# Trunk of four gated feed-forward steps, RWKV mixing, convolution and final norm

A Trainium2 kernel in Tile, and a series of changes to it. Each change is traced through the code, then its result is given.

`trunk` walks the steps of `PROG`, and `Net` records their instructions as `Op` objects in `Sched`, with their dependencies on earlier ops. Projections split weights and activations into a high and a low F32R half and add three matmuls per block into a PSUM tile of tag `"b"`; weights stream in through `wfetch`, and activations live in 76 SBUF slots of tag `"s"`. `order` then simulates the engines' clocks and places, one per trip, a ready op that `fits` the free slots of every tag. It may also put warming matmuls in front of a tensor op, which stand as `None` in `out`. `emit` issues that list in order, and the framework adds the semaphores and gives each tile its slot at its first write.

## The inputs

The reference program's inputs, by name, type and shape:

~~~text
x: float32 [1, 512, 1024]
norm_gains: float32 [2, 3, 1024]
ffn_w_gate: float32 [2, 2, 1024, 2816]
ffn_w_up: float32 [2, 2, 1024, 2816]
ffn_w_down: float32 [2, 2, 2816, 1024]
rwkv_mu: float32 [1, 6, 1024]
rwkv_w_rkv: float32 [1, 3, 1024, 1024]
rwkv_w0: float32 [1, 1024]
rwkv_w1: float32 [1, 1024, 64]
rwkv_w2: float32 [1, 64, 1024]
rwkv_a0: float32 [1, 1024]
rwkv_a1: float32 [1, 1024, 64]
rwkv_a2: float32 [1, 64, 1024]
rwkv_g1: float32 [1, 1024, 160]
rwkv_g2: float32 [1, 160, 1024]
rwkv_k_k: float32 [1, 1024]
rwkv_k_a: float32 [1, 1024]
rwkv_r_k: float32 [1, 16, 64]
rwkv_ln_gain: float32 [1, 1024]
rwkv_ln_bias: float32 [1, 1024]
rwkv_w_out: float32 [1, 1024, 1024]
conv_w_in: float32 [1, 1024, 2048]
conv_b_in: float32 [1, 2048]
conv_dw: float32 [1, 31, 1024]
conv_dw_b: float32 [1, 1024]
conv_ln_gain: float32 [1, 1024]
conv_ln_bias: float32 [1, 1024]
conv_w_out: float32 [1, 1024, 1024]
conv_b_out: float32 [1, 1024]
final_norm: float32 [1024]
~~~

## The kernel

This version passes the check below. Parts that the changes do not touch are left out, as marked.

~~~python
import heapq
import math
from contextlib import ExitStack
import numpy as np
import concourse.bass as bass
import concourse.bacc as bacc
import concourse.tile as tile
from concourse import mybir
from concourse.bass_utils import run_bass_kernel_spmd
F32 = mybir.dt.float32
F32R = mybir.dt.float32r
I32 = mybir.dt.int32
AF = mybir.ActivationFunctionType
ALU = mybir.AluOpType
P = 128
T = 512
D = 1024
NB = D // P
F = 2816
FB = F // P
GRP = 11
WT = 8
CH = 64
NC = T // CH
TB = T // P
H = T // 2
HB = TB // 2
GL = 80
CW = 31
RMS_EPS = 1e-6
LN_EPS = 1e-5
GN_EPS = 64e-5
L2_EPS = 1e-12
DEC = math.exp(-0.5)
SLOT = 520
NSLOT = 76
WB = 2
YW = 6
LOOK = 60
AHEAD = 3
VECS = ["g0", "g1", "g2", "g3", "g4", "g5", "fin",
        "mu0", "mu1", "mu2", "mu3", "mu4", "mu5",
        "w0", "a0", "kk", "ka", "rk", "lng", "lnb",
        "cba", "cbg", "dwb", "clg", "clb", "cbo"]
VIX = {n: i for i, n in enumerate(VECS)}
LEVELS = [16, 32]
TAPS = [(22, 9)] * 4 + [(12, 7)] * 4
HJ = 11
DEFER = 0
DKIND = ("v", "w")
WG = [(0, 8)]
ORDER = """K(0,1,2,3)+X("lora")+X("mr")+W2(0,1)+R(0,1)+A(0)+W2(2,3)+R(2,3)+A(1)
+K(4,5)+W2(4,5)+R(4,5)+K(6,7)+W2(6,7)+R(6,7)+X("g1")+X("mv")+V(0,1)
+B(0)+V(2,3)+A(2)+B(1)+V(4,5)+A(3)+B(2)+V(6,7)+A(4)+B(3)+A(5)+W(0,(0,8))+X("prep",1,0)
+B(4)+F(2)+A(6)+B(5)+F(2)+A(7)+B(6)+F(2)+B(7)""".replace("\n", "")
def cols(h):
    return slice(0, T) if h == 2 else slice(h * H, h * H + H)
def program():
    def gu(f, js, h=2):
        return [("gu", f, j, h) for j in js]
    def dn(f, js, last, h=2):
        return [("dn", f, tuple(js), m, h, last) for m in range(NB)]
    def ffn(f, j0=0):
        g = GRP if j0 < GRP else FB
        out = gu(f, range(j0, g)) + dn(f, range(g), g == FB)
        if g < FB:
            out += gu(f, range(g, FB)) + dn(f, range(g, FB), True)
        return out
    fill = gu(1, range(HJ), 0)
    K = lambda *ps: [("k", p) for p in ps]
    R = lambda *ps: [("r", p) for p in ps]
    V = lambda *ps: [("v", p) for p in ps]
    W2 = lambda *ps: [("w2", p) for p in ps]
    A = lambda u: [("a", u)]
    B = lambda u: [("b", u)]
    W = lambda h, g: [("w", h, m, g) for m in range(NB)]
    F = lambda n: [fill.pop(0) for _ in range(min(n, len(fill)))]
# ... lines 78 to 84 left out
PROG = program()
def constants():
    i = np.arange(CH)
    s, t = i[:, None], i[None, :]
    two = lambda m: np.concatenate([m, m], 0).astype(np.float32)
    parts = {}
    parts["ones"] = np.ones((P, P), np.float32)
    parts["ident"] = np.eye(P, dtype=np.float32)
    parts["bones"] = np.kron(np.eye(2), np.ones((CH, CH))).astype(np.float32)
    for h in range(2):
# ... lines 95 to 99 left out
    parts["gm"] = two(np.concatenate([strict, incl], 1))
    parts["id16"] = np.broadcast_to(np.eye(16).reshape(1, 256), (P, 256)).astype(np.float32)
    for b in LEVELS:
        parts[f"m{b}"] = two((s // (2 * b) == t // (2 * b)) & (s // b > t // b))
    parts["reset"] = np.broadcast_to((np.arange(T) % CH != 0), (P, T)).astype(np.float32)
    parts["sel"] = np.kron(np.eye(2), np.ones((CH, 1))).astype(np.float32)
    offs, o = {}, 0
    for k, v in parts.items():
        offs[k] = (o, o + v.shape[1])
        o += v.shape[1]
    return offs, np.concatenate(list(parts.values()), 1).astype(np.float32)
COFF, CARR = constants()
class Op:
    __slots__ = ("i", "engs", "meth", "args", "kw", "touch", "cost", "need", "succ", "ready",
                 "end", "eng", "aset", "rows", "bulk", "key")
SIGSET = {"Sigmoid": 1, "Tanh": 2, "Exp": 3, "Silu": 4}
class Sched:
    LAT = 0.2
    WINDOW = 1500
    TICK = 10.24 / 3
    WARM = 3072
    SMALL = 350
    MARG = 1.05
    FORCE = 2
    EARLY = 2
    def __init__(self, tc):
        self.tc = tc
        self.nc = tc.nc
        self.ops = []
        self.extra = []
        self.defer = 0
        self.warmer, self.warm0 = None, 0
        self.hist = {}
        self.cap = {}
        self.tiles = {}
        self.vector = _Rec(self, "vector")
        self.scalar = _Rec(self, "scalar")
        self.gpsimd = _Rec(self, "gpsimd")
        self.tensor = _Rec(self, "tensor")
        self.sync = _Rec(self, "sync")
        self.both = _Rec(self, "vector", "gpsimd")
        self.copier = _Rec(self, "scalar", "vector")
    def tile(self, pool, shape, dtype, name, tag, bufs):
        t = pool.tile(shape, dtype, name=name, tag=tag, bufs=bufs)
        self.cap[tag] = bufs
        self.tiles[t.tensor.name] = tag
        return t
    @staticmethod
    def box(ap):
        dims = [tuple(d) for d in ap.ap]
        off = ap.offset
        name = ap.tensor.name
        if ap.space == bass.MemoryType.DRAM:
            return name, 0, 1, off, off + sum((n - 1) * s for s, n in dims) + 1
        ps, pn = dims[0]
        p0 = off // ps if ps else 0
        f0 = off - p0 * ps
        if ap.space == bass.MemoryType.PSUM:
            return name, p0, p0 + pn, 0, T
        return name, p0, p0 + pn, f0, f0 + sum((n - 1) * s for s, n in dims[1:]) + 1
    def after(self, eng, ap, n=1):
        self.extra.append([eng, ap, n])
    def add(self, engs, meth, args, kw):
        op = Op()
        op.i = len(self.ops)
        op.engs, op.meth, op.args, op.kw = engs, meth, args, kw
        op.need, op.succ, op.ready, op.end, op.eng = 0, [], 0.0, None, None
        op.aset, op.rows, op.bulk = None, 0.0, False
        op.key = (op.i + (self.defer if engs[0] == "tensor" else 0), op.i)
        aps = [a for a in args if isinstance(a, bass.AP)]
# ... lines 170 to 173 left out
        if engs[0] == "tensor":
            op.bulk = args[1].dtype == F32R
            op.rows = n * (1 if op.bulk or meth == "transpose" else 2) * args[1].ap[0][1] / P
        op.cost = {e: self.price(e, meth, args, kw, aps, n) for e in engs}
        if meth == "activation":
# ... lines 179 to 181 left out
        for k, ap in enumerate(aps):
# ... lines 183 to 188 left out
            for e in h:
                o, w, a0, a1, b0, b1 = e
                if a0 < p1 and p0 < a1 and b0 < f1 and f0 < b1:
                    if (w or wr) and o is not op:
                        deps.add(o.i)
                    if wr and p0 <= a0 and a1 <= p1 and f0 <= b0 and b1 <= f1:
                        continue
                keep.append(e)
            keep.append((op, wr, p0, p1, f0, f1))
            self.hist[name] = keep
        for x in self.extra:
            if x[0] != engs[0]:
                continue
            x[2] -= 1
            name, p0, p1, f0, f1 = self.box(x[1])
            for o, w, a0, a1, b0, b1 in self.hist[name]:
                if w and a0 < p1 and p0 < a1 and b0 < f1 and f0 < b1 and o is not op:
                    deps.add(o.i)
        self.extra = [x for x in self.extra if x[2]]
        for d in deps:
            self.ops[d].succ.append(op)
        op.need = len(deps)
        self.ops.append(op)
    @staticmethod
    def lag(a, b):
        if b == "tensor":
            return 0.0 if a == "tensor" else 0.26
        if a == "tensor":
            return 0.2
        return 0.1 if a == b == "gpsimd" else 0.14
    def price(self, e, meth, args, kw, aps, n):
# ... lines 220 to 222 left out
        if e == "tensor":
            lhs = args[1]
            k, m = lhs.ap[0][1], lhs.ap[1][1]
            if lhs.dtype == F32R:
                return max(0.107, n * 0.4219e-3)
            if meth == "transpose":
                return 0.109
            full = max(0.2, n * 1.676e-3)
            return full if m > 64 else max(0.08, n * 0.95e-3)
        psum = any(a.space == bass.MemoryType.PSUM for a in aps)
        if e == "vector":
            if meth == "tensor_scalar" and not psum:
                return 0.115 + n * 0.9e-3 if n >= CH else 0.08
            fast = meth == "tensor_copy" and not psum
            ptr = sum(1 for a in aps[1:] if a.ap[0][1] >= CH and a.ap[1][1] == 1 and len(a.ap) == 2)
            return (66 + n * (0.5 if fast else 1.0)) / 960 + (0.06 if ptr and n >= CH else 0)
        if e == "scalar":
            ptr = sum(1 for a in aps[2:])
# ... lines 241 to 245 left out
        if meth == "tensor_scalar":
            return 0.14 + n * 5.2e-3
        return 0.11 + n * (2.23e-3 if len([a for a in aps if a.ap[1:]]) > 2 else 1.1e-3)
    def order(self):
        ops = self.ops
        users = {}
        for op in ops:
            for t in op.touch:
                users.setdefault(t, []).append(op.i)
        left = {t: len(u) for t, u in users.items()}
        ev = {}
        for t, u in users.items():
            ev.setdefault(self.tiles[t], []).append((u[0], 1, t))
            ev[self.tiles[t]].append((u[-1], -1, t))
        for l in ev.values():
            l.sort(key=lambda v: (v[0], -v[1]))
        evpos = {g: 0 for g in ev}
        live, free_at = {g: 0 for g in ev}, {g: [0.0] * self.cap[g] for g in ev}
        state = {t: 0 for t in users}
        win, act, warm = 0, 0.0, False
        clock = {"vector": 0.0, "scalar": 0.0, "gpsimd": 0.0, "tensor": 0.0, "sync": 0.0}
        dma = [0.0]
        aset = [None]
        ready = {e: [] for e in clock}
        ready["bulk"] = []
        done = [False] * len(ops)
        front = 0
        for op in ops:
            if op.need == 0:
                for e in op.engs:
                    heapq.heappush(ready[e], op.key)
        out = []
        def fits(op):
            new = {}
            for t in op.touch:
                if state[t] == 0:
                    new.setdefault(self.tiles[t], []).append(t)
            when = 0.0
            for g, ts in new.items():
                k = live[g] + len(ts)
                if k > self.cap[g]:
                    return None
                when = max(when, sorted(free_at[g])[len(ts) - 1])
                if op.i == front:
                    continue
                cnt = k
                l = ev[g]
                j = evpos[g]
                while j < len(l) and (l[j][0] < front and state[l[j][2]] == 2):
                    j += 1
                evpos[g] = j
                skip = set(ts)
                while j < len(l) and l[j][0] < op.i:
                    i, d, t = l[j]
                    j += 1
                    if t in skip:
                        continue
                    if d > 0:
                        if state[t] == 0:
                            cnt += 1
                            if cnt > self.cap[g]:
                                return None
                    elif state[t] != 2:
                        cnt -= 1
            return when
        total = len(ops)
        while front < total:
            best = None
            for e, h in ready.items():
                if e == "bulk":
                    continue
                tmp, cand, n = [], None, 0
                while h and n < LOOK:
                    k = heapq.heappop(h)
                    i = k[1]
                    if done[i]:
                        continue
                    tmp.append(k)
                    n += 1
                    op = ops[i]
                    if i > front + self.WINDOW:
                        continue
                    if len(op.engs) > 1:
                        o = [x for x in op.engs if x != e][0]
                        if max(clock[o], op.ready) + op.cost[o] < max(clock[e], op.ready) + op.cost[e]:
                            continue
                    w = fits(op)
                    if w is None:
                        continue
                    st = max(clock[e], op.ready, w)
                    if cand is None or st < cand[0] - 1e-9:
                        cand = (st, i)
                    if st <= clock[e] + 1e-9:
                        break
                for k in tmp:
                    heapq.heappush(h, k)
                if cand and (best is None or cand < best[:2]):
                    best = (cand[0], cand[1], e)
            if best is None:
                f = ops[front]
                raise RuntimeError(f"cannot place {f.meth} {f.touch} {live} {f.need} {[t for t in state if state[t] == 1]}")
            st, i, e = best
            op = ops[i]
            if e == "tensor" and not op.bulk and st <= clock[e] + 0.3:
                rest = (win + 1) * self.TICK - st
                low = 0 < rest and act + self.SMALL * rest < self.WARM * self.MARG
                h = ready["bulk"]
                while low and h:
                    kj = heapq.heappop(h)
                    j = kj[1]
                    if done[j]:
                        continue
                    o = ops[j]
                    w = fits(o)
                    if w is not None and max(o.ready, w) <= st + 0.05:
                        st = max(clock[e], o.ready, w)
                        i, op = j, o
                    else:
                        heapq.heappush(h, kj)
                    break
            if e == "tensor" and self.warmer and ops[self.warm0].end is not None:
                while live["b"] < self.cap["b"]:
                    t = clock[e]
                    while t >= (win + 1) * self.TICK:
                        warm, act, win = act >= self.WARM, 0.0, win + 1
                    if sorted(free_at["b"])[0] > t:
                        break
                    wc = 0.216 if warm else 0.432
                    rest = (win + 1) * self.TICK - t
                    n = math.ceil((self.WARM * 1.01 - act) / T)
                    if n <= 0 or rest < n * wc:
                        break
                    last = rest < (n + self.EARLY) * wc and n <= self.FORCE and not op.bulk
                    if st - t < wc and not last:
                        break
                    act += T
                    clock[e] = t + wc
                    k = free_at["b"].index(min(free_at["b"]))
                    free_at["b"][k] = clock[e] + self.LAT
                    st = max(st, clock[e])
                    out.append(None)
            c = op.cost[e]
            if e == "tensor":
                while st >= (win + 1) * self.TICK:
                    warm, act, win = act >= self.WARM, 0.0, win + 1
                c *= 1 if warm else 2
                rest = (win + 1) * self.TICK - st
                f = min(1.0, rest / c)
                act += f * op.rows
                if f < 1:
                    warm, act, win = act >= self.WARM, (1 - f) * op.rows, win + 1
            if op.meth == "dma_start":
                clock[e] = st + (0.06 if e == "sync" else 0.09)
                if e == "sync":
                    dma[0] = max(dma[0], st) + c
                    op.end = dma[0] + 2.3
                else:
                    op.end = st + c
            else:
                if op.aset and op.aset != aset[0]:
                    if not (op.aset == 2 and aset[0]):
                        c += 1.3
                        aset[0] = op.aset
                op.end = st + c
                clock[e] = op.end
            op.eng = e
            done[i] = True
            out.append(op)
            while front < total and done[front]:
                front += 1
            for t in op.touch:
                g = self.tiles[t]
                if state[t] == 0:
                    state[t] = 1
                    live[g] += 1
                    free_at[g].remove(min(free_at[g]))
                left[t] -= 1
                if left[t] == 0:
                    state[t] = 2
                    live[g] -= 1
                    free_at[g].append(op.end + self.LAT)
            for s in op.succ:
                s.need -= 1
                s.ready = max(s.ready, op.end + self.lag(e, s.engs[0]))
                if s.need == 0:
                    for x in s.engs:
                        heapq.heappush(ready[x], s.key)
                    if s.bulk:
                        heapq.heappush(ready["bulk"], s.key)
        self.span = max(clock.values())
        return out
    def emit(self):
        for op in self.order():
            if op is None:
                self.tc.keep_in_program_order(self.warmer())
                continue
            m = op.meth
            eng = getattr(self.nc, op.eng)
            if m == "copy":
                m = "copy" if op.eng == "scalar" else "tensor_copy"
            self.tc.keep_in_program_order(getattr(eng, m)(*op.args, **op.kw))
class _Rec:
    def __init__(self, s, *engs):
        self.s, self.engs = s, engs
    def __getattr__(self, meth):
        return lambda *a, **k: self.s.add(self.engs, meth, a, k)
class Net:
    def __init__(self, ctx, tc, xT, wst, cvec, cst, dwv, outT):
        self.tc = tc
        self.s = Sched(tc)
        self.nc = nc = self.s
        self.wst = wst
        self.outT = outT
        self.dwv = dwv
        ep = ctx.enter_context
        self.cp = ep(tc.tile_pool(name="cp", bufs=1))
        self.wp = ep(tc.tile_pool(name="wp", bufs=WB))
        self.sp = ep(tc.tile_pool(name="sp", bufs=NSLOT))
        self.ms = ep(tc.tile_pool(name="ms", bufs=2))
        self.ps = ep(tc.tile_pool(name="ps", bufs=6, space=bass.MemoryType.PSUM))
        self.dp = ep(tc.tile_pool(name="dp", bufs=1, space=bass.MemoryType.DRAM))
        self.vec = self.cp.tile([P, len(VECS), NB], F32, name="vec")
        nc.sync.dma_start(self.vec, cvec)
        self.x = []
        for b in range(NB):
            t = self.slot(f"x{b}")
            nc.sync.dma_start(t, xT[:, b])
            self.x.append(t)
        self.cst = self.cp.tile([P, cst.shape[1]], F32, name="cst")
        nc.sync.dma_start(self.cst, cst)
        self.wtiles = {}
        self.wnext = 0
        self.wpos = 0
        self.leng = nc.vector
        self.cnt = 0
        self.idr = self.cp.tile([P, P], F32R, name="idr")
        nc.scalar.copy(self.idr, self.c("ident"))
        self.s.warmer, self.s.warm0 = self.warm, len(self.s.ops) - 1
        self.sq, self.rs, self.fs = {}, {}, {}
    def c(self, name):
        a, b = COFF[name]
        return self.cst[:, a:b]
    def slot(self, name, dt=F32, n=T):
        t = self.s.tile(self.sp, [P, SLOT], dt, name, "s", NSLOT)
        return t[:, :n]
    def v(self, name, b):
        return self.vec[:, VIX[name], b:b + 1]
    def psum(self, name):
        return self.s.tile(self.ps, [P, T], F32, name, "b", 6)
    def warm(self):
        self.cnt += 1
        t = self.ps.tile([P, T], F32, name=f"warm{self.cnt}", tag="b", bufs=6)
        rhs = self.idr.unsqueeze(1).broadcast_to([P, T // P, P])
        return self.tc.nc.tensor.matmul(t.rearrange("p (a b) -> p a b", b=P), self.idr, rhs,
                                        start=True, stop=True)
    def wfetch(self):
        i = self.wnext
        nc = self.nc
        self.wnext += 1
        raw = self.s.tile(self.wp, [P, WT, P], F32, f"wr{i}", "wr", 3)
        nc.sync.dma_start(raw, self.wst[i])
        h = self.s.tile(self.wp, [P, WT, P], F32R, f"wh{i}", "wh", WB)
        l = self.s.tile(self.wp, [P, WT, P], F32R, f"wl{i}", "wl", WB)
        nc.scalar.copy(h, raw)
        self.leng.tensor_tensor(l, raw, h.bitcast(F32), ALU.subtract)
        self.wtiles[i] = (h, l)
    def wblk(self):
        i, j = divmod(self.wpos, WT)
        self.wpos += 1
        while self.wnext <= i + 1 and self.wnext < self.wst.shape[0]:
            self.wfetch()
        h, l = self.wtiles[i]
        return h[:, j, :], l[:, j, :]
    def mmw(self, ps, wh, wl, xh, xl, start, stop):
        mm = self.nc.tensor.matmul
        mm(ps, wh, xh, start=start, stop=False)
        mm(ps, wh, xl, start=False, stop=False)
        mm(ps, wl, xh, start=False, stop=stop)
    def mm3(self, ps, xh, xl, start, stop):
        wh, wl = self.wblk()
        self.mmw(ps, wh, wl, xh, xl, start, stop)
    def proj(self, ps, acts):
        n = len(acts)
        for kb in range(n):
            self.mm3(ps, *acts[kb], kb == 0, kb == n - 1)
    def split(self, src, name, eng=None, out=None):
        nc = self.nc
        h, l = out or (self.slot(name + "h", F32R), self.slot(name + "l", F32R))
        nc.scalar.copy(h, src)
        (eng or nc.vector).tensor_tensor(l, src, h.bitcast(F32), ALU.subtract)
        return h, l
    def pair(self, out, lhs, rhs, start, stop):
        for h in range(2):
            sl = slice(CH * h, CH * h + CH)
            self.nc.tensor.matmul(out[sl], lhs[sl], rhs[sl], start=start, stop=stop)
    def turn(self, out, src):
        for t in range(TB):
            sl = slice(t * P, t * P + P)
            self.nc.tensor.transpose(out[:, sl], src[:, sl], self.c("ident"))
    def scratch(self, name):
        t = self.dp.tile([P, 2400], F32, name=name)
        view = lambda off, ap: bass.AP(tensor=t.tensor, offset=off, ap=ap)
        cs = CH * T + CH
        whole = [view(i * 4 * cs, [[T, P], [cs, n], [1, CH]]) for i, n in ((0, NC), (0, 4), (1, 4))]
        return whole + [view(h * CH * T, [[16 * T + 16, 32], [T, 16], [1, 16]]) for h in range(2)]
    def rsqrt(self, y, v, n):
        nc = self.nc
        self.cnt += 1
        y0 = self.s.tile(self.ms, [P, 64], I32, f"rq{self.cnt}", "rq", 2)[:, :n]
        a = self.s.tile(self.ms, [P, 64], F32, f"ra{self.cnt}", "ra", 2)[:, :n]
        nc.vector.tensor_scalar(y0, v.bitcast(I32), -0.5, 1597463007.0, ALU.mult, ALU.add)
        src = y0.bitcast(F32)
        for _ in range(3):
            nc.vector.tensor_tensor(a, src, src, ALU.mult)
            nc.vector.scalar_tensor_tensor(a, a, -0.5, v, ALU.mult, ALU.mult)
            nc.vector.scalar_tensor_tensor(y, a, 1.5, src, ALU.add, ALU.mult)
            src = y
    def prep_block(self, b, gname, nm, h, l, cs):
        nc = self.nc
        nc.scalar.mul(h, self.x[b][:, cs], self.v(gname, b))
        nc.vector.scalar_tensor_tensor(l, self.x[b][:, cs], self.v(gname, b), h.bitcast(F32),
                                       ALU.mult, ALU.subtract)
        return h, l
    def prep_full(self, gname, nm):
        return [self.prep_block(b, gname, nm, self.slot(f"{nm}h{b}", F32R),
                                self.slot(f"{nm}l{b}", F32R), cols(2)) for b in range(NB)]
    def prep_half(self, gname, nm, h):
        out = []
        for b in range(NB):
            if b % 2 == 0:
                th, tl = (self.slot(f"{nm}{x}{h}_{b}", F32R) for x in "hl")
            c = cols(b % 2)
            out.append(self.prep_block(b, gname, nm, th[:, c], tl[:, c], cols(h)))
        return out
    def sq_block(self, b, nm, h=2):
        nc = self.nc
        c = cols(h)
        if b == 0:
            if nm not in self.sq:
                self.sq[nm] = self.slot(f"{nm}sq")
            nc.scalar.activation(self.sq[nm][:, c], self.x[b][:, c], AF.Square)
        else:
            s = self.slot(f"{nm}sq{b}_{h}")[:, c]
            nc.scalar.activation(s, self.x[b][:, c], AF.Square)
            nc.gpsimd.tensor_tensor(self.sq[nm][:, c], self.sq[nm][:, c], s, ALU.add)
    def rstd(self, nm, h=2):
        nc = self.nc
        ts = range(*cols(h).indices(T))[::P]
        n = len(ts)
        if nm not in self.rs:
            self.rs[nm] = self.slot(nm + "rs")
        ps = self.psum(f"{nm}st{h}")
        for i, t in enumerate(ts):
            nc.tensor.matmul(ps[:, i:i + 1], self.sq[nm][:, t:t + P],
                             self.c("ones")[:, 0:1], start=True, stop=True)
        m = self.s.tile(self.ms, [P, TB], F32, f"{nm}ms{h}", "rm", 2)[:, :n]
        y = self.s.tile(self.ms, [P, TB], F32, f"{nm}ry{h}", "ry", 2)[:, :n]
# ... lines 603 to 605 left out
    def bcast(self, m, y, nm, r):
        nc = self.nc
        n = m.shape[1]
        self.rsqrt(y, m, n)
        bc = self.psum(nm + "bc")
        for t in range(n):
            nc.tensor.matmul(bc[:, t * P:(t + 1) * P], y[:, t:t + 1].broadcast_to([P, P]),
                             self.c("ident"), start=True, stop=True)
        nc.scalar.copy(r, bc[:, :n * P])
    def state(self, f):
        return self.fs.setdefault(f, {"acts": {}, "rs": set(), "hid": {}})
    def step_prep(self, f, h):
        g, nm = f"g{(0, 2, 3, 5)[f]}", f"f{f}_{h}"
        self.state(f)["acts"][h] = self.prep_full(g, nm) if h == 2 else self.prep_half(g, nm, h)
    def step_gu(self, f, j, h):
        nc = self.nc
        st = self.state(f)
        cs = cols(h)
        n = cs.stop - cs.start
        acts = st["acts"][h] if h in st["acts"] else [(a[:, cs], b[:, cs]) for a, b in st["acts"][2]]
        pg = self.psum(f"f{f}g{j}_{h}")[:, :n]
        self.proj(pg, acts)
        for i in ({0, 1} if h == 2 else {h}) - st["rs"]:
            whole = h == 2 and not st["rs"]
            self.rstd(f"n{f}", 2 if whole else i)
            st["rs"] |= {0, 1} if whole else {i}
            if whole:
                break
        rs = self.rs[f"n{f}"][:, cs]
        pu = self.psum(f"f{f}u{j}_{h}")[:, :n]
# ... lines 636 to 641 left out
        nc.vector.tensor_tensor(g, pu, s, ALU.mult)
        if j not in st["hid"]:
            st["hid"][j] = [self.slot(f"f{f}h{j}{x}", F32R) for x in "hl"]
        self.split(g, None, out=[t[:, cs] for t in st["hid"][j]])
    def step_dn(self, f, js, m, h, last):
        nc = self.nc
        cs = cols(h)
        hid = self.state(f)["hid"]
        pd = self.psum(f"f{f}d{m}_{js[0]}_{h}")[:, :cs.stop - cs.start]
        self.proj(pd, [[t[:, cs] for t in hid[j]] for j in js])
        x = self.x[m][:, cs]
        nc.vector.scalar_tensor_tensor(x, pd, 0.5, x, ALU.mult, ALU.add)
        if last:
            self.sq_block(m, ("nr", "n2", "nc", "nf")[f], h)
    def step_rwkv(self):
# ... lines 657 to 659 left out
        self.xspill = xspill = self.dp.tile([P, NB, T], F32, name="xspill")
        xn = []
        for b in range(NB):
# ... lines 663 to 665 left out
            nc.sync.dma_start(xspill[:, b], self.x[b])
            xn.append(t)
        self.xn = xn
        self.om = om = self.cp.tile([P, 6, NB], F32, name="om")
        i0 = VIX["mu0"]
        gp.tensor_scalar(om, self.vec[:, i0:i0 + 6, :], -1.0, 1.0, ALU.mult, ALU.add)
        self.hv = hv = self.cp.tile([P, 3, NB], F32, name="hv")
        gp.tensor_scalar(hv[:, 0], self.vec[:, VIX["a0"]], 0.5, None, ALU.mult)
        gp.tensor_scalar(hv[:, 1], self.vec[:, VIX["ka"]], 0.5, None, ALU.mult)
        gp.tensor_scalar(hv[:, 2], self.vec[:, VIX["ka"]], -0.5, 1.0, ALU.mult, ALU.add)
        self.dl = [self.scratch(f"dl{i}") for i in range(2)]
# ... lines 677 to 681 left out
        self.ku, self.ru, self.vu, self.su = {}, {}, {}, {}
        self.yo, self.gate, self.back = {}, {}, False
        self.carry = self.slot("carry")
        self.units = {u: self.unit(u) for u in range(NB)}
        self.mk = self.mix(2)
        self.rn = {}
    def mix(self, i):
        nc = self.nc
        out = []
        for b in range(NB):
            t = self.slot(f"mt{i}_{b}")
            nc.scalar.mul(t, self.xn[b][:, 1:], self.om[:, i, b:b + 1])
            nc.vector.scalar_tensor_tensor(t, self.xn[b][:, :T], self.v(f"mu{i}", b), t,
                                           ALU.mult, ALU.add)
            out.append(self.split(t, f"mx{i}_{b}", nc.gpsimd if b % 2 else nc.vector))
        return out
    def unpack(self, d, nm, p, ps, op):
        for h in range(2):
            u = NB // 2 * h + p // 2
            if u not in d:
                d[u] = self.slot(f"{nm}{u}")
            op(d[u][:, cols(p % 2)], ps[:, cols(h)])
    def step_k(self, p):
# ... lines 705 to 708 left out
        self.proj(ps, self.mk)
        self.unpack(self.ku, "ku", p, ps, nc.scalar.copy)
        sq = self.slot(f"ksq{p}")
        nc.scalar.activation(sq, ps, AF.Square, scale=self.v("kk", p))
        for t in range(TB):
            o = p % 2 * 2 * TB + t * 2
            nc.tensor.matmul(self.kps[:, o:o + 2], sq[:, t * P:(t + 1) * P],
                             self.c("sel"), start=True, stop=True)
        if p % 2:
            kn = self.s.tile(self.ms, [P, 4 * TB], F32, f"kn{p}", "kn", 2)
            self.rn[p // 2] = self.s.tile(self.ms, [P, 4 * TB], F32, f"rn{p}", "rn", NB // 2)
            nc.vector.tensor_scalar(kn, self.kps[:, :4 * TB], L2_EPS * L2_EPS, None, ALU.max)
            self.rsqrt(self.rn[p // 2], kn, 4 * TB)
    def step_lora(self):
# ... lines 723 to 731 left out
        act.activation(lt[:CH], pw[:CH], AF.Tanh)
        act.copy(lt[CH:], pa[CH:])
        self.lth, self.ltl = self.split(lt, "lt")
    def step_w2(self, p):
        ps = self.psum(f"w2_{p}")
        wh, wl = self.wblk()
        self.mmw(ps, wh[:CH], wl[:CH], self.lth[:CH], self.ltl[:CH], True, True)
        self.unpack(self.su, "su", p, ps, lambda o, i: self.nc.scalar.activation(
            o, i, AF.Sigmoid, bias=self.v("w0", p)))
    def step_g1(self):
        nc = self.nc
        mg = self.mix(5)
        self.gh = []
        for i in range(2):
            ps = self.psum(f"g1_{i}")
            self.proj(ps, mg)
            t = self.slot(f"gl{i}")
            nc.scalar.activation(t, ps, AF.Sigmoid)
            self.gh.append(self.split(t, f"gl{i}", nc.gpsimd))
    def step_mr(self):
        self.mr = self.mix(0)
    def step_mv(self):
        self.mv = self.mix(3)
    def step_r(self, p):
        ps = self.psum(f"r{p}")
        self.proj(ps, self.mr)
        self.unpack(self.ru, "ru", p, ps, self.nc.scalar.copy)
    def step_v(self, p):
        ps = self.psum(f"v{p}")
        self.proj(ps, self.mv)
        self.unpack(self.vu, "vu", p, ps, self.nc.scalar.copy)
    def step_a(self, u):
        next(self.units[u])
    def step_b(self, u):
        next(self.units[u])
    def step_w(self, h, m, g):
        nc = self.nc
        u0 = NB // 2 * h
        if not self.back:
            self.back = True
            for b in range(NB):
                self.x[b] = self.slot(f"xr{b}")
                self.s.after("sync", self.yo[max(0, g[1] // 2 - 2)][1])
                nc.sync.dma_start(self.x[b], self.xspill[:, b])
        ps = self.psum(f"wo{h}_{m}_{g[0]}")[:, :H]
        self.s.after("tensor", self.yo[u0 + max(0, g[1] // 2 - 2)][1])
        self.proj(ps, [[t[:, cols(p % 2)] for t in self.yo[u0 + p // 2]] for p in range(*g)])
        x = self.x[m][:, cols(h)]
# ... lines 780 to 782 left out
    def unit(self, p):
# ... lines 784 to 790 left out
        S = lambda n: self.slot(f"{n}_{p}")
# ... lines 792 to 831 left out
        KA = lambda h, c: ka[h][c // 4][:, c % 4].rearrange("p a t -> p (a t)")
        pc = self.s.tile(self.ms, [P, NC], F32, f"pc{p}", "pc", 3)
# ... lines 834 to 883 left out
        G = lambda l, c, kind: l[c // 4][:, c % 4, kind, :]
# ... lines 885 to 941 left out
        MV, UV = [S(f"mv{h}") for h in range(2)], [S(f"uv{h}") for h in range(2)]
# ... lines 943 to 956 left out
        for ci in range(NC):
# ... lines 958 to 962 left out
            pz = self.s.tile(self.ps, [P, T], F32, f"z{p}_{c}", "z", 2)
            z = self.s.tile(self.ms, [P, CH], F32, f"z{p}_{c}", "zs", 4)
# ... lines 965 to 996 left out
        m = self.s.tile(self.ms, [P, 8], F32, f"gm{p}", "gm", 2)
        ry = self.s.tile(self.ms, [P, 8], F32, f"gr{p}", "gr", 2)
# ... lines 999 to 1021 left out
    def step_conv(self):
        nc = self.nc
        vec, gp, act = nc.vector, nc.gpsimd, nc.scalar
        dw = self.cp.tile([P, NB, CW], F32, name="dw")
# ... lines 1026 to 1058 left out
        m = self.s.tile(self.ms, [P, TB], F32, "lm", "rm", 2)
        y = self.s.tile(self.ms, [P, TB], F32, "ly", "ry", 2)
# ... lines 1061 to 1106 left out
    def step_final(self):
        nc = self.nc
        rs = self.rstd("nf")
        for b in range(NB):
            o = self.slot(f"o{b}")
            nc.vector.scalar_tensor_tensor(o, self.x[b], self.v("fin", b), rs, ALU.mult, ALU.mult)
            nc.sync.dma_start(self.outT[:, b], o)
def blocks(w):
    k, n = w.shape
    return w.reshape(k // P, P, n // P, P).transpose(2, 0, 1, 3)
class Weights:
    def __init__(self, i):
        ix = [(l, j) for l in range(2) for j in range(2)]
        self.gate = [blocks(i["ffn_w_gate"][a]) for a in ix]
        self.up = [blocks(i["ffn_w_up"][a]) for a in ix]
        self.down = [blocks(i["ffn_w_down"][a]) for a in ix]
        self.r, self.k, self.v = (blocks(i["rwkv_w_rkv"][0, j]) for j in range(3))
        self.w1a1 = blocks(np.concatenate([i["rwkv_w1"][0], i["rwkv_a1"][0]], 1))
        g1, g2 = i["rwkv_g1"][0], i["rwkv_g2"][0]
        z = np.zeros((D, P - GL), np.float32)
        self.g1 = blocks(np.concatenate([g1[:, :GL], z, g1[:, GL:], z], 1))
        self.g2 = blocks(np.concatenate([g2[:GL], z.T, g2[GL:], z.T], 0))
        self.w2 = blocks(np.concatenate([i["rwkv_w2"][0], i["rwkv_a2"][0]], 0))
        self.wo = blocks(i["rwkv_w_out"][0])
        self.ci, self.co = blocks(i["conv_w_in"][0]), blocks(i["conv_w_out"][0])
# ... lines 1132 to 1168 left out
def stream(parts):
    s = np.concatenate(parts)
    pad = -s.shape[0] % WT
    if pad:
        s = np.concatenate([s, np.zeros((pad, P, P), np.float32)])
    return np.ascontiguousarray(s.reshape(-1, WT, P, P).transpose(0, 2, 1, 3))
def xlay(x):
    return np.ascontiguousarray(x[0].T.reshape(NB, P, T).transpose(1, 0, 2))
_INS = ["xT", "wst", "cvec", "cst", "dwv"]
def layout(i):
    w = Weights(i)
    dw = i["conv_dw"][0].T.reshape(NB, P, CW).transpose(1, 0, 2)
    return {"xT": xlay(i["x"]), "wst": stream([b for s in PROG for b in w.of(*s)]),
            "cvec": vectors(i), "cst": CARR, "dwv": np.ascontiguousarray(dw)}
def trunk(tc, xT, wst, cvec, cst, dwv, outT):
    with ExitStack() as ctx:
        n = Net(ctx, tc, xT, wst, cvec, cst, dwv, outT)
        for b in range(NB):
            n.sq_block(b, "n0")
        for kind, *a in PROG + [("final",)]:
            n.s.defer = DEFER if (kind in DKIND or kind == "gu" and a[2] < 2) else 0
            getattr(n, "step_" + kind)(*a)
        n.s.emit()
def kernel(**inputs):
    arrays = layout({k: np.asarray(v) for k, v in inputs.items()})
    nc = bacc.Bacc("TRN2", target_bir_lowering=False, num_devices=1)
    args = [nc.dram_tensor(n, arrays[n].shape, F32, kind="ExternalInput").ap() for n in _INS]
    out = nc.dram_tensor("outT", (P, NB, T), F32, kind="ExternalOutput").ap()
    with tile.TileContext(nc) as tc:
        trunk(tc, *args, out)
    r = run_bass_kernel_spmd(nc, [arrays], core_ids=[0])
    o = np.asarray(r.results[0]["outT"])
    return np.ascontiguousarray(o.transpose(1, 0, 2).reshape(D, T).T)[None]
~~~

## The check

Each version is built for the chip and then run in the instruction-level simulator with its race detector on. The run must end, and the outputs must be finite and agree with the reference within bounds. A version can fail by a data race (a PSUM bank conflict among them), a semaphore race, a deadlock, NaN or inf, wrong values, a read of memory that it has not written, or a refusal by the build. The simulator fills memory that was never written with NaN and refuses most reads of bytes that still belong to an earlier tile. Tile gives a tile its slot at its first write; tiles of one tag take their slots in the order in which the code first writes them, while other ready work may be reordered; a deadlock over slots is found when the kernel is built.

## Change 1, to the kernel above

~~~diff
--- before.py
+++ after.py
@@ -478,9 +478,6 @@
         self.wpos = 0
         self.leng = nc.vector
         self.cnt = 0
-        self.idr = self.cp.tile([P, P], F32R, name="idr")
-        nc.scalar.copy(self.idr, self.c("ident"))
-        self.s.warmer, self.s.warm0 = self.warm, len(self.s.ops) - 1
         self.sq, self.rs, self.fs = {}, {}, {}
     def c(self, name):
         a, b = COFF[name]
~~~

The change removes the `idr` tile, the `nc.scalar.copy` that fills it, and the assignment of `self.s.warmer` and `self.s.warm0` in `Net.__init__`. Two things are to be checked: whether `order` and `emit` never reach `warm`, which reads `self.idr`, and whether the order placed without warming matmuls still gives every tile of tag `"b"` a slot without a deadlock.

`Sched.__init__` still runs `self.warmer, self.warm0 = None, 0`, and no printed line assigns `warmer` after it. The guard in `order` reads `if e == "tensor" and self.warmer and ops[self.warm0].end is not None:`. With `None` in the middle it is false for every op, so `out.append(None)` never runs. `emit` calls `self.warmer()` only for a `None` entry. `warm` remains a method that nothing printed calls, and no printed line outside it looks up the missing `self.idr`.

Every tile of tag `"b"` is now one that a recorded op touches. `order` places an op only if `live[g] + len(ts)` stays within `self.cap[g]`, which is six. An op ahead of `front` is also refused when a first use recorded before it would be left without a slot, and with `DEFER` at 0 the `front` op has the lowest key on its engine. In the emitted list a seventh first write therefore stands behind the last access of one of the six tiles before it. Every slot wait points backwards, as does every data wait, since an op is placed only once its `need` is 0, so no circle can close.

Verdict: it passes the check.

Result: the version passed the check.

## Change 2, to the kernel above

~~~diff
--- before.py
+++ after.py
@@ -120,8 +120,7 @@
     WARM = 3072
     SMALL = 350
     MARG = 1.05
-    FORCE = 2
-    EARLY = 2
+    WMARG = 1.1
     def __init__(self, tc):
         self.tc = tc
         self.nc = tc.nc
@@ -346,6 +345,7 @@
                 raise RuntimeError(f"cannot place {f.meth} {f.touch} {live} {f.need} {[t for t in state if state[t] == 1]}")
             st, i, e = best
             op = ops[i]
+            low = False
             if e == "tensor" and not op.bulk and st <= clock[e] + 0.3:
                 rest = (win + 1) * self.TICK - st
                 low = 0 < rest and act + self.SMALL * rest < self.WARM * self.MARG
@@ -364,26 +364,25 @@
                         heapq.heappush(h, kj)
                     break
             if e == "tensor" and self.warmer and ops[self.warm0].end is not None:
-                while live["b"] < self.cap["b"]:
+                n = 0
+                while live["b"] < self.cap["b"] and n < 8:
                     t = clock[e]
                     while t >= (win + 1) * self.TICK:
                         warm, act, win = act >= self.WARM, 0.0, win + 1
-                    if sorted(free_at["b"])[0] > t:
+                    rest = (win + 1) * self.TICK - t
+                    wc = 0.216 if warm else 0.432
+                    f = sorted(free_at["b"])[0]
+                    gap = st - t > wc and max(t, f) + wc < st + 0.05
+                    need = act + self.SMALL * max(0.0, (win + 1) * self.TICK - st) < self.WARM * self.WMARG
+                    if not need or f > t or not (gap or (low and not op.bulk)):
                         break
-                    wc = 0.216 if warm else 0.432
-                    rest = (win + 1) * self.TICK - t
-                    n = math.ceil((self.WARM * 1.01 - act) / T)
-                    if n <= 0 or rest < n * wc:
-                        break
-                    last = rest < (n + self.EARLY) * wc and n <= self.FORCE and not op.bulk
-                    if st - t < wc and not last:
-                        break
-                    act += T
+                    act += 512
                     clock[e] = t + wc
-                    k = free_at["b"].index(min(free_at["b"]))
-                    free_at["b"][k] = clock[e] + self.LAT
+                    free_at["b"].remove(f)
+                    free_at["b"].append(clock[e] + self.LAT)
                     st = max(st, clock[e])
                     out.append(None)
+                    n += 1
             c = op.cost[e]
             if e == "tensor":
                 while st >= (win + 1) * self.TICK:
~~~

The change rewrites the conditions under which `order` inserts warming matmuls, replacing `FORCE` and `EARLY` with `WMARG`, `low` and a limit of eight. Two things are to be checked: whether each inserted warming tile leaves a slot of tag `"b"` for the op placed after it, and whether `low`, `n` and `f` hold defined, current values wherever the loop and the code after it read them.

`free_at["b"]` starts with six entries; a tile's first placed op removes one and its last appends one, so it holds `cap` minus `live` entries. `while live["b"] < self.cap["b"] and n < 8:` therefore always finds an `f`, and `remove(f)` with `append` keeps the count. `live` is untouched, so the op that `fits` accepted still has its slots. A warming tile has one access, its matmul, which stands earlier in `out` than the next first write. That write waits only on earlier entries, and so does the warming matmul itself, which is placed only while `live["b"]` is below the cap. The Trainium skill's TensorE page states that matmuls complete in program order, and the warming matmul waits for no later one. The main loop still ends on `front < total`, so no `None` displaces an op.

`low = False` runs for every chosen op before the bulk test can set it, and `op.bulk` is read after a possible swap of `op`. `n = 0` opens each warming loop, and the search resets its own `n` for every heap. `f` is assigned before `gap` and the break test read it; the code below assigns `rest` and `f` anew before their use. Nothing printed reads `FORCE` or `EARLY` any more.

Verdict: it passes the check.

Result: the version passed the check.

## Change 3, on top of change 2

~~~diff
--- before.py
+++ after.py
@@ -46,7 +46,7 @@
 LEVELS = [16, 32]
 TAPS = [(22, 9)] * 4 + [(12, 7)] * 4
 HJ = 11
-DEFER = 0
+DEFER = 600
 DKIND = ("v", "w")
 WG = [(0, 8)]
 ORDER = """K(0,1,2,3)+X("lora")+X("mr")+W2(0,1)+R(0,1)+A(0)+W2(2,3)+R(2,3)+A(1)
@@ -119,8 +119,8 @@
     TICK = 10.24 / 3
     WARM = 3072
     SMALL = 350
-    MARG = 1.05
-    WMARG = 1.1
+    MARG = 1.25
+    WMARG = 1.0
     def __init__(self, tc):
         self.tc = tc
         self.nc = tc.nc
@@ -308,7 +308,7 @@
                         cnt -= 1
             return when
         total = len(ops)
-        while front < total:
+        while len(out) < total:
             best = None
             for e, h in ready.items():
                 if e == "bulk":
~~~

The change sets `DEFER` to 600, `MARG` to 1.25 and `WMARG` to 1.0, and ends the loop of `order` on `len(out)`. Two things are to be checked: whether `len(out)` reaches `total` only once every op is placed, given the warming loop's `out.append(None)`, and whether the deferred tensor keys keep the `front` op placeable within `LOOK` and the slots.

Each trip runs `out.append(op)` once, and the warming loop adds `out.append(None)` to the same list. The `idr` copy needs only the `cst` DMA, which goes ahead of the weights, and has the lowest key on `scalar`. At the first matmul the tensor clock is 0.0, `f` is 0.0, `wc` is 0.432 and `st` exceeds a DMA's 2.3. `need` compares `act` plus at most 350 × 1.113 = 390 with 3072 × 1.0, and `gap` holds at t = 0, 0.432, 0.864, 1.296 and 1.728. At least five `None` entries go in, the fifth with `act` at 2048 before it. `len(out)` so reaches `total` at least five ops early.

A deferred `front` op has a key 600 higher. If nothing could be placed, the code would raise `RuntimeError`, so this place cannot shorten the list silently.

The last ops to be placed come from the end of `step_final`, whose multiplies all need `rs`. The last five placed would be the multiply of `o6`, the DMA of `o5`, the multiply of `o7`, and the DMAs of `o6` and `o7`. Those blocks of `outT` stay unwritten, and `kernel` returns them as NaN.

Verdict: it produces NaN or inf.

Result: the version produced NaN or inf.

~~~text
output 0 (1, 512, 1024): relative error nan (under 2e-2 is asked for); farthest at (0, 0, 0): nan for 1.0680879354476929; 524288 of 524288 elements are not finite
~~~
